# A change to a kernel

A Trainium2 kernel in Tile. Each change is traced through the code before it is run; then its result is given, and at the end why.

## The inputs

From the reference program:

~~~python
D_MODEL = 1024
BATCH = 1
SEQ = 128
DEPTH = 2
DEC_BATCH = 1
DEC_SEQ = 512
PAST_LEN = 256
GRID_W = 64
HEAD_DIM = 64
MIX_WIDTH = D_MODEL
DIFF_WIDTH = MIX_WIDTH // 2
GQA_WIDTH = MIX_WIDTH - DIFF_WIDTH
DIFF_HEADS = DIFF_WIDTH // (2 * HEAD_DIM)
GQA_Q_HEADS = GQA_WIDTH // HEAD_DIM
GQA_KV_HEADS = 2
GQA_REP = GQA_Q_HEADS // GQA_KV_HEADS
DIFF_QK_COLS = 2 * DIFF_HEADS * HEAD_DIM
DIFF_V_COLS = DIFF_HEADS * 2 * HEAD_DIM
GQA_Q_COLS = GQA_Q_HEADS * HEAD_DIM
GQA_KV_COLS = GQA_KV_HEADS * HEAD_DIM
IN_COLS = 2 * DIFF_QK_COLS + DIFF_V_COLS + GQA_Q_COLS + 2 * GQA_KV_COLS
IN_SPLITS = (DIFF_QK_COLS,
             2 * DIFF_QK_COLS,
             2 * DIFF_QK_COLS + DIFF_V_COLS,
             2 * DIFF_QK_COLS + DIFF_V_COLS + GQA_Q_COLS,
             2 * DIFF_QK_COLS + DIFF_V_COLS + GQA_Q_COLS + GQA_KV_COLS)
FFN_HIDDEN = ((8 * D_MODEL + 3 * 256 - 1) // (3 * 256)) * 256
Q_BLOCK = 128
ROPE_THETA = 10000.0
EPS = 1e-6
~~~

The reference program's inputs, by name, type and shape:

~~~text
x_prompt: float32 [1, 128, 1024]
x_sample: float32 [1, 512, 1024]
cache_diff_k: float32 [1, 2, 256, 4, 2, 64]
cache_diff_v: float32 [1, 2, 256, 4, 128]
cache_gqa_k: float32 [1, 2, 256, 2, 64]
cache_gqa_v: float32 [1, 2, 256, 2, 64]
c: float32 [1, 1024]
c_ctx: float32 [1024]
w_mod: float32 [2, 1024, 6144]
b_mod: float32 [2, 6144]
norm_attn: float32 [2, 1024]
w_in: float32 [2, 1024, 2304]
q_norm_a: float32 [2, 64]
k_norm_a: float32 [2, 64]
lambda_q1: float32 [2, 64]
lambda_k1: float32 [2, 64]
lambda_q2: float32 [2, 64]
lambda_k2: float32 [2, 64]
subln: float32 [2, 128]
q_norm_b: float32 [2, 64]
k_norm_b: float32 [2, 64]
w_out: float32 [2, 1024, 1024]
norm_ffn: float32 [2, 1024]
w_gate_up: float32 [2, 1024, 5632]
w_down: float32 [2, 2816, 1024]
~~~

## The kernel

This version passes the check below. Lines that stand in the diff are not repeated here, as marked.

~~~python
import math
import numpy as np
import concourse.bacc as bacc
import concourse.bass as bass
import concourse.tile as tile
from concourse import mybir
from concourse.bass_utils import run_bass_kernel_spmd
from concourse.masks import make_identity
F32 = mybir.dt.float32
F32R = mybir.dt.float32r
I32 = mybir.dt.int32
AF = mybir.ActivationFunctionType
ALU = mybir.AluOpType
AX = mybir.AxisListType
PSUM = bass.MemoryType.PSUM
P = 128
D = 1024
KC = D // P
DEPTH = 2
SEQ = 128
DEC = 512
NT = SEQ + DEC
NTILE = NT // P
PAST = 256
HID = 2816
GRID_W = 64
HD = 64
EPS = 1e-6
HALF = NT // 2
NKEY = DEC + SEQ + PAST
CTX0 = DEC
OLD0 = DEC + SEQ
PARTS = (8, 8, 6)
class Net:
    def __init__(self, nc, tc, ins, outs, pools):
        self.nc, self.tc, self.ins, self.outs = nc, tc, ins, outs
        self.sb, self.ps = pools
        self.flip = 0
# ... lines 39 to 49 stand in the diff
        if bias is None:
            nc.scalar.activation(hi, src, AF.Copy)
            nc.vector.tensor_tensor(lo, src, hi.bitcast(F32), ALU.subtract)
        else:
            nc.scalar.activation(hi, src, AF.Identity, bias=bias)
            nc.vector.scalar_tensor_tensor(lo, src, bias, hi.bitcast(F32), ALU.add, ALU.subtract)
    def rsqrt(self, out, src, scale, n):
        v = self.nc.vector
        a = self.t([P, 32], "rs_a", bufs=2)[:, :n]
        b = self.t([P, 32], "rs_b", bufs=2)[:, :n]
        c = self.t([P, 32], "rs_c", bufs=2)[:, :n]
        v.tensor_scalar(a, src, scale, EPS, ALU.mult, ALU.add)
        v.tensor_scalar(b.bitcast(I32), a.bitcast(I32), 1, None, ALU.logical_shift_right)
        v.tensor_scalar(c.bitcast(I32), b.bitcast(I32), -1, 0x5F3759DF, ALU.mult, ALU.add)
        for i in range(3):
            v.scalar_tensor_tensor(b, c, -0.5, a, ALU.mult, ALU.mult)
            v.tensor_tensor(b, b, c, ALU.mult)
            v.scalar_tensor_tensor(out if i == 2 else c, b, 1.5, c, ALU.add, ALU.mult)
    def setup(self):
        nc, ins = self.nc, self.ins
        self.ident = self.t([P, P], "ident")
        make_identity(nc, self.ident)
        self.ones = self.t([P, 1], "ones")
        nc.vector.memset(self.ones, 1.0)
        self.rope = self.t([P, 4, 2 * HD], "rope")
        self.rows = []
        for l in range(DEPTH):
            r = self.t([P, P], "rows", bufs=2)
            nc.vector.memset(r, 0.0)
            nc.sync.dma_start(r[0:48], ins["b_mod"][l].rearrange("(r c) -> r c", c=P))
            nc.sync.dma_start(r[48:56], ins["norm_attn"][l].rearrange("(r c) -> r c", c=P))
            nc.sync.dma_start(r[56:64], ins["norm_ffn"][l].rearrange("(r c) -> r c", c=P))
            nc.sync.dma_start(r[64:65], ins["subln"][l:l + 1])
            if l == 0:
                nc.sync.dma_start(r[72:80], ins["c"].rearrange("o (r c) -> (o r) c", c=P))
                nc.sync.dma_start(r[80:88], ins["c_ctx"].rearrange("(r c) -> r c", c=P))
            self.rows.append(r)
        self.vec, self.modT = [], []
        for l in range(DEPTH):
            pt = self.mm()
            nc.tensor.transpose(pt[:, 0:P], self.rows[l], self.ident)
            v = self.t([P, 96], "vec", bufs=2)
            nc.vector.tensor_copy(v, pt[:, 0:96])
            self.vec.append(v)
            self.modT.append(self.t([P, 48, 2], "modT", bufs=2))
        self.cT = self.t([P, KC, 32], "cT")
        nc.vector.memset(self.cT, 0.0)
        nc.scalar.activation(self.cT[:, :, 0], self.vec[0][:, 72:80], AF.Silu)
        nc.scalar.activation(self.cT[:, :, 1], self.vec[0][:, 80:88], AF.Silu)
    def setup_layers(self):
        nc, ins = self.nc, self.ins
        nc.sync.dma_start(self.rope, ins["rope"].rearrange("(t p) d -> p t d", p=P))
        self.gain, self.nlam = [], []
        for l in range(DEPTH):
            g = self.t([P, 4, HD], "gain", bufs=2)
            for i, n in enumerate(("q_norm_a", "k_norm_a", "q_norm_b", "k_norm_b")):
                nc.sync.dma_start(g[:, i], ins[n][l].partition_broadcast(P))
            lv = self.t([P, 4, HD], "P", bufs=3)
            for i, n in enumerate(("lambda_q1", "lambda_q2", "lambda_k1", "lambda_k2")):
                nc.sync.dma_start(lv[:, i], ins[n][l].partition_broadcast(P))
            for i in (0, 2):
                nc.vector.tensor_scalar(g[:, i], g[:, i], HD ** -0.5, None, ALU.mult)
            self.gain.append(g)
            s = self.t([P, 2], "lams", bufs=1)
            nc.vector.tensor_tensor(lv[:, 0:2], lv[:, 0:2], lv[:, 2:4], ALU.mult)
            nc.vector.tensor_reduce(s, lv[:, 0:2], AX.X, ALU.add)
            nc.scalar.activation(s, s, AF.Exp)
            lam = self.t([P, 1], "lam", bufs=2)
            init = 0.8 - 0.6 * math.exp(-0.3 * l)
            nc.vector.scalar_tensor_tensor(lam, s[:, 0:1], init, s[:, 1:2], ALU.add, ALU.subtract)
            self.nlam.append(lam)
            nc.vector.tensor_scalar(self.vec[l][:, 64:65], self.vec[l][:, 64:65], 1.0 - init, None, ALU.mult)
    def load_x(self):
        nc, ins = self.nc, self.ins
        self.xT = [self.t([P, NT], f"x{k}") for k in range(KC)]
        halves = {}
        for h in range(2):
            for t in range(NTILE):
                xt = self.t([P, 512], f"k{h * NTILE + t}")
                src = ins["x_prompt"][0] if t == 0 else ins["x_sample"][0, (t - 1) * P:t * P]
                nc.sync.dma_start(xt, src[:, h * 512:(h + 1) * 512])
# ... lines 131 to 152 stand in the diff
        for i in range(4):
            nc.tensor.transpose(pt[:, i * P:(i + 1) * P], m[:, i * P:(i + 1) * P], self.ident)
        for c in range(2):
            src = pt.rearrange("p (i j c) -> p j i c", i=4, j=4)[:, :, :, c]
# ... lines 157 to 162 stand in the diff
        self.ssq = self.t([P, NT], "PT", bufs=2)
    def stat_add(self, k):
        nc = self.nc
        if k == 0:
            nc.scalar.activation(self.ssq, self.xT[0], AF.Square)
        else:
            sq = self.t([P, NT], "P", bufs=3)
            nc.scalar.activation(sq, self.xT[k], AF.Square)
            nc.vector.tensor_tensor(self.ssq, self.ssq, sq, ALU.add)
    def scale_vec(self, l, which):
        nc = self.nc
        a = self.t([P, KC, 2], "A", bufs=2)
        off = 48 if which == 0 else 56
        mo = 8 if which == 0 else 32
        for c in range(2):
            nc.vector.scalar_tensor_tensor(a[:, :, c], self.modT[l][:, mo:mo + KC, c], 1.0,
                                           self.vec[l][:, off:off + KC], ALU.add, ALU.mult)
        return a
    def norm(self, l, which):
        nc = self.nc
        a = self.scale_vec(l, which)
        sh = 0 if which == 0 else 3
        st = self.mm()
        for t in range(NTILE):
# ... lines 187 to 193 stand in the diff
        hi = [self.t([P, NT], f"hi{k}", F32R) for k in range(KC)]
        lo = [self.t([P, NT], f"lo{k}", F32R) for k in range(KC)]
        segs = ((0, P, 1), (P, HALF, 0), (HALF, NT, 0))
        for s, e, c in segs:
            for k in range(KC):
                tmp = self.t([P, NT], "Q", bufs=6)[:, 0:e - s]
                nc.vector.scalar_tensor_tensor(tmp, self.xT[k][:, s:e], a[:, k, c:c + 1], rb[:, s:e],
                                               ALU.mult, ALU.mult)
                self.split(hi[k][:, s:e], lo[k][:, s:e], tmp, bias=self.m(l, sh, k, c))
        return hi, lo
    def wstream(self):
        ins = self.ins
        specs = []
        def rows(w):
            return lambda c0, n: lambda raw: [(raw[:, :, 0:n], w[:, c0:c0 + n].rearrange("(k p) c -> p k c", p=P))]
        for l in range(DEPTH):
            w = ins["w_in"][l]
            for b in self.blocks:
                c0 = b[1]
                key = ("in", l, c0)
                if b[0] == "qb":
                    r0 = b[2]
                    def load(raw, w=w, r0=r0):
                        out = []
                        for r in range(2):
                            for g in range(2):
                                c = 1536 + g * 256 + (r0 + r) * HD
                                out.append((raw[:, :, (2 * r + g) * HD:(2 * r + g + 1) * HD],
                                            w[:, c:c + HD].rearrange("(k p) c -> p k c", p=P)))
                        return out
                else:
                    load = rows(w)(c0, 256)
                for i in range(2):
                    specs.append((key, KC, load, (slice(4 * i, 4 * i + 4), slice(0, 256)), [4, 256]))
            w = ins["w_out"][l]
            for c0 in range(0, D, 256):
                def load(raw, w=w, c0=c0):
                    out = [(raw[:, 0:4, :], w[0:512, c0:c0 + 256].rearrange("(k p) c -> p k c", p=P))]
                    for g in range(2):
                        out.append((raw[g * 64:(g + 1) * 64, 4:8, :],
                                    w[512 + g * 256:512 + (g + 1) * 256, c0:c0 + 256].rearrange("(r p) c -> p r c", p=HD)))
                    return out
                for i in range(2):
                    specs.append((("out", l, c0), KC, load, (slice(0, KC), slice(i * P, (i + 1) * P)), [KC, P]))
            j0 = 0
            for n in PARTS:
                w = ins["w_gate_up"][l]
                for j in range(j0, j0 + n, 2):
                    for i in range(2):
                        for u in range(2):
                            c0 = u * HID + j * P
                            specs.append((("gu", l, c0), KC, rows(w)(c0, 256),
                                          (slice(0, KC), slice(i * P, (i + 1) * P)), [KC, P]))
                w = ins["w_down"][l][j0 * P:(j0 + n) * P]
                for c0 in range(0, D, 256):
                    for i in range(2):
                        specs.append((("dn", l, j0, c0), n, rows(w)(c0, 256),
                                      (slice(0, n), slice(i * P, (i + 1) * P)), [n, P]))
                j0 += n
        self.specs = specs
        self.raws, self.wt, self.pos, self.prepped, self.loaded = {}, {}, 0, 0, 0
    def w_load(self, upto):
        while self.loaded < min(upto, len(self.specs)):
            key, n, load, sl, shape = self.specs[self.loaded]
            if key not in self.raws:
                raw = self.t([P, 2048], "raw", bufs=2)
                v = raw.rearrange("p (k c) -> p k c", c=256)[:, 0:n]
                for dst, src in load(v):
                    self.nc.sync.dma_start(dst, src)
                self.raws[key] = v
            self.loaded += 1
    def w_prep(self, upto):
        upto = min(upto, len(self.specs))
        while self.prepped < upto:
            i = self.prepped
            self.w_load(i + 1)
            key, n, load, sl, shape = self.specs[i]
            src = self.raws[key][:, sl[0], sl[1]]
            hi = self.t([P, 1024], "whi", F32R, bufs=4).rearrange("p (k c) -> p k c", c=shape[1])[:, 0:shape[0]]
            lo = self.t([P, 1024], "wlo", F32R, bufs=4).rearrange("p (k c) -> p k c", c=shape[1])[:, 0:shape[0]]
            self.split(hi, lo, src)
            self.wt[i] = (hi, lo)
            self.prepped += 1
    def w_next(self, ahead=2):
        i = self.pos
        self.w_prep(i + 1 + ahead)
        self.pos += 1
        return self.wt.pop(i)
    def prod(self, out, pairs):
        n = len(pairs)
        for i, ((lh, ll), (rh, rl)) in enumerate(pairs):
            self.nc.tensor.matmul(out, lhsT=lh, rhs=rh, start=(i == 0), stop=False)
            self.nc.tensor.matmul(out, lhsT=lh, rhs=rl, start=False, stop=False)
            self.nc.tensor.matmul(out, lhsT=ll, rhs=rh, start=False, stop=(i == n - 1))
# ... lines 288 to 347 stand in the diff
        nc.vector.tensor_tensor(v, v, r.unsqueeze(3).broadcast_to([P, NTILE, 2, HD]), ALU.mult)
        f = d.rearrange("p t (h e) -> p (t h) e", e=HD)
        nc.gpsimd.tensor_tensor(f, f, self.gain[l][:, gi:gi + 1].broadcast_to([P, 2 * NTILE, HD]), ALU.mult)
        lat = v[:, 1:NTILE]
        tmp = self.t([P, 4, 2, HD], "PT", bufs=2)
        hh = HD // 2
        cos, sin = self.rope[:, :, 0:HD], self.rope[:, :, HD:2 * HD]
        for a in range(2):
            s = sin[:, :, a * hh:(a + 1) * hh].unsqueeze(2).broadcast_to([P, 4, 2, hh])
            nc.gpsimd.tensor_tensor(tmp[:, :, :, a * hh:(a + 1) * hh], lat[:, :, :, (1 - a) * hh:(2 - a) * hh], s,
                                    ALU.mult)
        nc.vector.tensor_tensor(lat, lat, cos.unsqueeze(2).broadcast_to([P, 4, 2, HD]), ALU.mult)
        nc.vector.tensor_tensor(lat, lat, tmp, ALU.add)
    def load_cache(self, l):
# ... lines 362 to 368 stand in the diff
        nc = self.nc
# ... lines 370 to 379 stand in the diff
        src = ps[:, 0:NKEY]
        nc.scalar.activation(ka[0:64], src[0:64], AF.Copy)
        nc.scalar.activation(kb[64:128], src[64:128], AF.Copy)
        nc.vector.tensor_tensor(ka[64:128], src[0:64], ka[0:64].bitcast(F32), ALU.subtract)
        nc.vector.tensor_tensor(kb[0:64], src[64:128], kb[64:128].bitcast(F32), ALU.subtract)
    def scores(self, Q, j, ks, t):
        nc = self.nc
        Qd, Ql = Q[j], Q[2]
        s = self.S()
# ... lines 389 to 418 stand in the diff
        src = ps[:, 0:NT]
        for j in range(2):
            half = src[64 * j:64 * j + 64]
            nc.scalar.activation(Q[j][64 * j:64 * j + 64], half, AF.Copy)
# ... lines 423 to 466 stand in the diff
        st = self.mm()
        for h in range(4):
            o = self.q[h].rearrange("p t c -> p (t c)")
            sq = self.t([P, NT], "P", bufs=3)
            nc.scalar.activation(sq, o, AF.Square)
            for t in range(NTILE):
                c = h * NTILE + t
                nc.tensor.matmul(st[:, c:c + 1], lhsT=sq[:, t * P:(t + 1) * P], rhs=self.ones, start=True, stop=True)
# ... lines 475 to 482 stand in the diff
                                 start=True, stop=True)
            nc.vector.scalar_tensor_tensor(o, o, self.vec[l][:, 64:65], rb[:, 0:NT], ALU.mult, ALU.mult)
            self.split(hi[h], lo[h], o)
    def residual(self, l, act, which, n, last):
        nc = self.nc
        hi, lo = act
        if last:
            self.stat_begin()
        for mb in range(KC):
            w = self.w_next()
            s, a0, a1 = self.acc2()
            for out, c in ((a0, 0), (a1, HALF)):
                self.prod(out, [((w[0][:, k], w[1][:, k]), (hi[k][:, c:c + HALF], lo[k][:, c:c + HALF]))
                                for k in range(n)])
            x = self.xT[mb]
            for b, e, c, src in ((0, P, 1, a0[:, 0:P]), (P, HALF, 0, a0[:, P:HALF]), (HALF, NT, 0, a1)):
                nc.vector.scalar_tensor_tensor(x[:, b:e], src, self.m(l, which, mb, c), x[:, b:e], ALU.mult, ALU.add)
            if last:
                self.stat_add(mb)
    def ffn(self, l, h):
        nc = self.nc
        hi, lo = h
        for pi, n in enumerate(PARTS):
            ahi = [None] * n
            alo = [None] * n
            for j in range(n):
                wg = self.w_next()
                g, g0, g1 = self.acc2()
                for out, c in ((g0, 0), (g1, HALF)):
                    self.prod(out, [((wg[0][:, k], wg[1][:, k]), (hi[k][:, c:c + HALF], lo[k][:, c:c + HALF]))
                                    for k in range(KC)])
                sg = self.t([P, 2, HALF], "P", bufs=3)
                nc.scalar.activation(sg, g.rearrange("p (t c) -> p t c", c=512)[:, :, 0:HALF], AF.Silu)
                wu = self.w_next()
                u, u0, u1 = self.acc2()
                for out, c in ((u0, 0), (u1, HALF)):
                    self.prod(out, [((wu[0][:, k], wu[1][:, k]), (hi[k][:, c:c + HALF], lo[k][:, c:c + HALF]))
                                    for k in range(KC)])
                nc.vector.tensor_tensor(sg, u.rearrange("p (t c) -> p t c", c=512)[:, :, 0:HALF], sg, ALU.mult)
                ahi[j] = self.t([P, NT], f"k{j}", F32R)
                alo[j] = self.t([P, NT], f"q{j}", F32R)
                self.split(ahi[j], alo[j], sg.rearrange("p t c -> p (t c)"))
            self.residual(l, (ahi, alo), 5, n, pi == len(PARTS) - 1 and l < DEPTH - 1)
# ... lines 526 to 532 stand in the diff
            src = ps[:, 0:NT].rearrange("p (t c) -> p t c", c=P)
            if k % 2:
                nc.vector.tensor_copy(o, src)
            else:
                nc.scalar.copy(o, src)
            nc.sync.dma_start(self.outs["yp"][0][:, k * P:(k + 1) * P], o[:, 0])
            nc.sync.dma_start(self.outs["ys"][0][:, k * P:(k + 1) * P].rearrange("(t p) c -> p t c", p=P), o[:, 1:])
    def run(self):
# ... lines 541 to 567 stand in the diff
        "subln", "q_norm_b", "k_norm_b", "w_out", "norm_ffn", "w_gate_up", "w_down")
_OUTS = (("yp", (1, SEQ, D)), ("ys", (1, DEC, D)), ("dk", (1, DEPTH, SEQ, 4, 2, HD)), ("dv", (1, DEPTH, SEQ, 4, 2 * HD)),
         ("gk", (1, DEPTH, SEQ, 2, HD)), ("gv", (1, DEPTH, SEQ, 2, HD)))
def rope_table():
    t = np.arange(DEC)
    freqs = np.float32(10000.0) ** (-np.arange(0, HD // 2, 2, dtype=np.float32) / np.float32(HD // 2))
    row = (t // GRID_W).astype(np.float32)[:, None] * freqs
    col = (t % GRID_W).astype(np.float32)[:, None] * freqs
    ang = np.concatenate([row, col], axis=-1).astype(np.float32)
    c, s = np.cos(ang), np.sin(ang)
    return np.ascontiguousarray(np.concatenate([c, c, -s, s], axis=-1).astype(np.float32))
def kernel(**inputs):
    nc = bacc.Bacc("TRN2", target_bir_lowering=False, num_devices=1, dynamic_dma_scratch_size=1024)
    arrays, ins, outs = {}, {}, {}
    for name in _INS + ("rope",):
        a = rope_table() if name == "rope" else np.ascontiguousarray(inputs[name])
        arrays["in_" + name] = a
        ins[name] = nc.dram_tensor("in_" + name, a.shape, mybir.dt.from_np(a.dtype), kind="ExternalInput").ap()
    for name, shape in _OUTS:
        outs[name] = nc.dram_tensor("out_" + name, shape, F32, kind="ExternalOutput").ap()
    with tile.TileContext(nc, schedule_with_timeline_sim=True) as tc:
        with tc.tile_pool(name="sb", bufs=1) as sb, tc.tile_pool(name="ps", bufs=1, space=PSUM) as ps:
            Net(nc, tc, ins, outs, (sb, ps)).run()
    r = run_bass_kernel_spmd(nc, [arrays], core_ids=[0])
    got = r.results[0]
    return tuple(got["out_" + name] for name, _ in _OUTS)
~~~

## The check

Each version is built for the chip and then run in the instruction-level simulator with its race detector on. The run must end, and the outputs must be finite and agree with the reference within bounds. A version can fail by a data race, a semaphore race, a deadlock, NaN or inf, wrong values, a read of memory that it has not written, or a refusal by the build. The simulator fills memory that was never written with NaN and refuses most reads of bytes that still belong to an earlier tile. Tile gives a tile its slot at its first write; tiles of one tag take their slots in the order in which the code first writes them, while other ready work may be reordered; a deadlock over slots is found when the kernel is built.

## Change 1, to the kernel above

~~~diff
--- before.py
+++ after.py
@@ -39,11 +39,16 @@
     def t(self, shape, tag, dt=F32, bufs=1):
         return self.sb.tile(shape, dt, tag=tag, name=tag, bufs=bufs)
     def S(self):
-        return self.ps.tile([P, 1024], F32, tag="S", name="S", bufs=3)
+        return self.ps.tile([P, 1024], F32, tag="S", name="S", bufs=2)
+    def T(self):
+        return self.ps.tile([P, 1024], F32, tag="T", name="T", bufs=1)
+    def ST(self):
+        self.flip = (self.flip + 1) % 3
+        return self.S() if self.flip else self.T()
     def mm(self):
         return self.ps.tile([P, 512], F32, tag="mm", name="mm", bufs=2)
     def acc2(self):
-        s = self.S()
+        s = self.ST()
         return s, s[:, 0:HALF], s[:, 512:512 + HALF]
     def split(self, hi, lo, src, bias=None):
         nc = self.nc
@@ -131,22 +136,34 @@
                 halves[h, t] = xt
         self.stat_begin()
         for k in range(KC):
-            ps = self.S()
+            ps = self.ST()
             for t in range(NTILE):
                 nc.tensor.transpose(ps[:, t * P:(t + 1) * P], halves[k // 4, t][:, (k % 4) * P:(k % 4 + 1) * P],
                                     self.ident)
             nc.vector.tensor_copy(self.xT[k], ps[:, 0:NT])
             self.stat_add(k)
-    def mod(self, l, g):
+    def mod(self, l, g, wide):
         nc = self.nc
         w = self.ins["w_mod"]
         acc = self.mm()
         for k in range(KC):
-            raw = self.t([P, 2048], "raw", bufs=2)
-            nc.sync.dma_start(raw, w[l, k * P:(k + 1) * P, g * 2048:(g + 1) * 2048])
+            src = w[l, k * P:(k + 1) * P, g * 2048:(g + 1) * 2048]
+            if wide and k % 2:
+                parts = [self.t([P, 1024], tag, bufs=4) for tag in ("whi", "wlo")]
+            else:
+                raw = self.t([P, 2048], "raw", bufs=2)
+                parts = [raw[:, 0:1024], raw[:, 1024:2048]]
+            if wide and k % 2:
+                for i in range(2):
+                    nc.sync.dma_start(parts[i], src[:, i * 1024:(i + 1) * 1024])
+            else:
+                nc.sync.dma_start(raw, src)
             for j in range(4):
-                nc.tensor.matmul(acc[32 * j:32 * j + 32, :], lhsT=self.cT[:, k, :], rhs=raw[:, j * 512:(j + 1) * 512],
+                nc.tensor.matmul(acc[32 * j:32 * j + 32, :], lhsT=self.cT[:, k, :],
+                                 rhs=parts[j // 2][:, (j % 2) * 512:(j % 2 + 1) * 512],
                                  start=(k == 0), stop=(k == KC - 1), tile_position=(0, 32 * j))
+            if k < KC - 1:
+                yield
         m = self.t([P, 512], "P", bufs=3)
         nc.vector.tensor_copy(m, acc)
         pt = self.mm()
@@ -157,6 +174,7 @@
             dst = self.modT[l][:, 16 * g:16 * g + 16, c].rearrange("p (j i) -> p j i", i=4)
             bias = self.vec[l][:, 16 * g:16 * g + 16].rearrange("p (j i) -> p j i", i=4)
             nc.vector.tensor_tensor(dst, src, bias, ALU.add)
+        yield
     def m(self, l, which, k, c):
         return self.modT[l][:, which * KC + k, c:c + 1]
     def stat_begin(self):
@@ -187,7 +205,7 @@
             nc.tensor.matmul(st[:, t:t + 1], lhsT=self.ssq[:, t * P:(t + 1) * P], rhs=self.ones, start=True, stop=True)
         r = self.t([P, NTILE], "rstd", bufs=2)
         self.rsqrt(r, st[:, 0:NTILE], 1.0 / D, NTILE)
-        rb = self.S()
+        rb = self.T()
         for t in range(NTILE):
             nc.tensor.matmul(rb[:, t * P:(t + 1) * P], lhsT=r[:, t:t + 1].broadcast_to([P, P]), rhs=self.ident,
                              start=True, stop=True)
@@ -288,60 +306,79 @@
     blocks = (("ka", 512, 0), ("ka", 768, 2), ("kv", 2048, 4), ("va", 1024, 0), ("va", 1280, 256),
               ("qa", 0, 0), ("qa", 256, 2), ("qb", 1536, 0), ("qb", 1792, 2))
     def project(self, l, h):
+        self.load_cache(l)
+        post, late = None, []
+        for i, block in enumerate(self.blocks):
+            done = self.project_block(l, h, block, i == len(self.blocks) - 1)
+            if post:
+                self.project_post(l, late, *post)
+            post = done
+        self.project_post(l, late, *post)
+        for f in late:
+            f()
+    def project_block(self, l, h, block, final):
+        nc = self.nc
+        hi, lo = h
+        kind, c0, arg = block
+        w = [self.w_next(0 if final else 2), self.w_next(0 if final else 2)]
+        dst = []
+        if kind in ("qa", "qb"):
+            pr0 = arg if kind == "qa" else arg + 4
+            dst = [self.t([P, NTILE, P], f"q{pr0 + i}") for i in range(2)]
+            self.q.update({pr0 + i: dst[i] for i in range(2)})
+        elif kind == "ka":
+            dst = [self.t([P, NTILE, P], "Q", bufs=6) for i in range(2)]
+        elif kind == "kv":
+            dst = [self.t([P, NTILE, P], "Q", bufs=6)]
+        nh = 2 * len(dst)
+        ss = self.t([P, NTILE * 4], "ss", bufs=2)[:, 0:NTILE * nh] if nh else None
+        for t0, nt in ((0, 2), (2, 2), (4, 1)):
+            ps = self.S() if nt == 2 else self.mm()
+            for i in range(nt):
+                tt = (t0 + i) * P
+                self.prod(ps[:, i * 512:i * 512 + 256],
+                          [((hi[k][:, tt:tt + P], lo[k][:, tt:tt + P]),
+                            (w[k // 4][0][:, k % 4], w[k // 4][1][:, k % 4])) for k in range(KC)])
+            pv = ps.rearrange("p (t c) -> p t c", c=512)[:, 0:nt]
+            if kind == "va":
+                nc.scalar.activation(self.V[:, t0:t0 + nt, arg:arg + 256], pv[:, :, 0:256], AF.Copy)
+                continue
+            for i, d in enumerate(dst):
+                nc.scalar.activation(d[:, t0:t0 + nt, :], pv[:, :, i * P:(i + 1) * P], AF.Copy)
+            if kind == "kv":
+                nc.scalar.activation(self.V[:, t0:t0 + nt, 512:640], pv[:, :, P:2 * P], AF.Copy)
+            sq = self.t([P, 2, 256], "P", bufs=3)[:, 0:nt, 0:nh * HD]
+            nc.scalar.activation(sq, pv[:, :, 0:nh * HD], AF.Square)
+            nc.vector.tensor_reduce(ss.rearrange("p (t h) -> p t h", t=NTILE)[:, t0:t0 + nt],
+                                    sq.rearrange("p t (h d) -> p t h d", d=HD), AX.X, ALU.add)
+        return kind, arg, dst, ss
+    def project_post(self, l, late, kind, arg, dst, ss):
         nc, outs = self.nc, self.outs
-        hi, lo = h
-        self.load_cache(l)
-        for kind, c0, arg in self.blocks:
-            w = [self.w_next(), self.w_next()]
-            if kind in ("qa", "qb"):
-                pr0 = arg if kind == "qa" else arg + 4
-                dst = [self.t([P, NTILE, P], f"q{pr0 + i}") for i in range(2)]
-                self.q.update({pr0 + i: dst[i] for i in range(2)})
-            elif kind == "ka":
-                dst = [self.t([P, NTILE, P], "Q", bufs=6) for i in range(2)]
+        for f in late:
+            f()
+        late.clear()
+        if kind == "va":
+            if arg:
+                late.append(lambda: nc.sync.dma_start(outs["dv"][0, l].rearrange("s h d -> s (h d)"),
+                                                      self.V[:, 0, 0:512]))
+            return
+        nh = 2 * len(dst)
+        r = self.t([P, NTILE * 4], "rq", bufs=2)[:, 0:NTILE * nh]
+        self.rsqrt(r, ss, 1.0 / HD, NTILE * nh)
+        r = r.rearrange("p (t h) -> p t h", t=NTILE)
+        gi = {"qa": 0, "ka": 1, "qb": 2, "kv": 3}[kind]
+        for i, d in enumerate(dst):
+            self.finish_heads(l, d, r[:, :, 2 * i:2 * i + 2], gi)
+            pr = arg + i
+            if kind == "ka":
+                late.append(lambda d=d, pr=pr: nc.sync.dma_start(
+                    outs["dk"][0, l, :, pr].rearrange("s c d -> s (c d)"), d[:, 0]))
             elif kind == "kv":
-                dst = [self.t([P, NTILE, P], "Q", bufs=6)]
-            nh = 0 if kind == "va" else 2 * len(dst)
-            ns = NTILE * max(nh, 1)
-            ss = self.t([P, NTILE * 4], "ss", bufs=2)[:, 0:ns]
-            ssv = ss.rearrange("p (t h) -> p t h", t=NTILE)
-            for t0, nt in ((0, 2), (2, 2), (4, 1)):
-                ps = self.S()
-                for i in range(nt):
-                    tt = (t0 + i) * P
-                    self.prod(ps[:, i * 512:i * 512 + 256],
-                              [((hi[k][:, tt:tt + P], lo[k][:, tt:tt + P]),
-                                (w[k // 4][0][:, k % 4], w[k // 4][1][:, k % 4])) for k in range(KC)])
-                pv = ps.rearrange("p (t c) -> p t c", c=512)[:, 0:nt]
-                if kind == "va":
-                    nc.scalar.activation(self.V[:, t0:t0 + nt, arg:arg + 256], pv[:, :, 0:256], AF.Copy)
-                    continue
-                for i, d in enumerate(dst):
-                    nc.scalar.activation(d[:, t0:t0 + nt, :], pv[:, :, i * P:(i + 1) * P], AF.Copy)
-                if kind == "kv":
-                    nc.scalar.activation(self.V[:, t0:t0 + nt, 512:640], pv[:, :, P:2 * P], AF.Copy)
-                sq = self.t([P, 2, 256], "P", bufs=3)[:, 0:nt, 0:nh * HD]
-                nc.scalar.activation(sq, pv[:, :, 0:nh * HD], AF.Square)
-                nc.vector.tensor_reduce(ssv[:, t0:t0 + nt], sq.rearrange("p t (h d) -> p t h d", d=HD),
-                                        AX.X, ALU.add)
-            if kind == "va":
-                if arg:
-                    nc.sync.dma_start(outs["dv"][0, l].rearrange("s h d -> s (h d)"), self.V[:, 0, 0:512])
-                continue
-            r = self.t([P, NTILE * 4], "rq", bufs=2)[:, 0:ns]
-            self.rsqrt(r, ss, 1.0 / HD, ns)
-            r = r.rearrange("p (t h) -> p t h", t=NTILE)
-            gi = {"qa": 0, "ka": 1, "qb": 2, "kv": 3}[kind]
-            for i, d in enumerate(dst):
-                self.finish_heads(l, d, r[:, :, 2 * i:2 * i + 2], gi)
-                if kind in ("ka", "kv"):
-                    pr = arg + i
-                    if kind == "ka":
-                        nc.sync.dma_start(outs["dk"][0, l, :, pr].rearrange("s c d -> s (c d)"), d[:, 0])
-                    else:
-                        nc.sync.dma_start(outs["gk"][0, l].rearrange("s h d -> s (h d)"), d[:, 0])
-                        nc.sync.dma_start(outs["gv"][0, l].rearrange("s h d -> s (h d)"), self.V[:, 0, 512:640])
-                    self.stack_keys(l, pr, d)
+                late.append(lambda d=d: nc.sync.dma_start(outs["gk"][0, l].rearrange("s h d -> s (h d)"), d[:, 0]))
+                late.append(lambda: nc.sync.dma_start(outs["gv"][0, l].rearrange("s h d -> s (h d)"),
+                                                      self.V[:, 0, 512:640]))
+            if kind in ("ka", "kv"):
+                self.stack_keys(l, pr, d)
     def finish_heads(self, l, d, r, gi):
         nc = self.nc
         v = d.rearrange("p t (h e) -> p t h e", e=HD)
@@ -362,7 +399,12 @@
         nc, ins = self.nc, self.ins
         self.q = {}
         self.V = self.t([P, NTILE + 2, 640], "V")
-        self.ks = {}
+        self.ks, self.ck = {}, {}
+        for pr in range(5):
+            ck = self.t([P, 2, P], f"q{pr + 3}")
+            old = ins["cache_diff_k"][0, l, :, pr] if pr < 4 else ins["cache_gqa_k"][0, l]
+            nc.sync.dma_start(ck, old.rearrange("(t p) a d -> p t (a d)", p=P))
+            self.ck[pr] = ck
         nc.sync.dma_start(self.V[:, NTILE:, 0:512], ins["cache_diff_v"][0, l].rearrange("(t p) h d -> p t (h d)", p=P))
         nc.sync.dma_start(self.V[:, NTILE:, 512:640], ins["cache_gqa_v"][0, l].rearrange("(t p) h d -> p t (h d)", p=P))
     def stack_keys(self, l, pr, d):
@@ -370,10 +412,8 @@
         ka = self.t([P, NKEY], f"k{2 * pr}", F32R)
         kb = self.t([P, NKEY], f"k{2 * pr + 1}", F32R)
         self.ks[pr] = (ka, kb)
-        ck = self.t([P, 2, P], "ck", bufs=2)
-        old = self.ins["cache_diff_k"][0, l, :, pr] if pr < 4 else self.ins["cache_gqa_k"][0, l]
-        nc.sync.dma_start(ck, old.rearrange("(t p) a d -> p t (a d)", p=P))
-        ps = self.S()
+        ck = self.ck[pr]
+        ps = self.T()
         tiles = [d[:, t] for t in range(1, NTILE)] + [d[:, 0]] + [ck[:, t] for t in range(2)]
         for i, src in enumerate(tiles):
             nc.tensor.transpose(ps[:, i * P:(i + 1) * P], src, self.ident)
@@ -389,30 +429,22 @@
         n = P if t == 0 else DEC + PAST
         cols = slice(t * P, (t + 1) * P)
         regs = ((0, P, CTX0),) if t == 0 else ((0, DEC, 0), (DEC, DEC + PAST, OLD0))
+        kk = ks[j]
         for a, b, k0 in regs:
-            kk = ks[j]
             nc.tensor.matmul(s[:, a:b], lhsT=Qd[:, cols], rhs=kk[:, k0:k0 + b - a], start=True, stop=False)
             nc.tensor.matmul(s[:, a:b], lhsT=Ql[64 * j:64 * j + 64, cols], rhs=kk[64 * j:64 * j + 64, k0:k0 + b - a],
                              start=False, stop=True)
         mx = self.t([P, 1], "mx", bufs=4)
         nc.vector.tensor_reduce(mx, s[:, 0:n], AX.X, ALU.max, negate=True)
-        p = self.t([P, DEC + PAST], "P", bufs=3)[:, 0:n]
+        p = self.t([P, 1024], "whi", bufs=4)[:, 0:n]
         den = self.t([P, 1], "den", bufs=4)
         nc.scalar.activation(p, s[:, 0:n], AF.Exp, bias=mx, accum_out=den)
         r = self.t([P, 1], "rden", bufs=4)
         nc.vector.reciprocal(r, den)
-        return p, r, n
-    def flip_weights(self, p, n):
-        nc = self.nc
-        ps = self.S()
-        for i in range(n // P):
-            nc.tensor.transpose(ps[:, i * P:(i + 1) * P], p[:, i * P:(i + 1) * P], self.ident)
-        pt = self.t([P, DEC + PAST], "PT", bufs=2)[:, 0:n]
-        nc.scalar.activation(pt, ps[:, 0:n], AF.Copy)
-        return pt
+        return p, r
     def stack_queries(self, pr):
         nc = self.nc
-        ps = self.S()
+        ps = self.T()
         for t in range(NTILE):
             nc.tensor.transpose(ps[:, t * P:(t + 1) * P], self.q[pr][:, t], self.ident)
         Q = [self.t([P, NT], "Q", F32R, bufs=6) for _ in range(3)]
@@ -423,44 +455,80 @@
             nc.scalar.activation(Q[j][64 - 64 * j:128 - 64 * j], half, AF.Copy)
             nc.vector.tensor_tensor(Q[2][64 * j:64 * j + 64], half, Q[j][64 * j:64 * j + 64].bitcast(F32), ALU.subtract)
         return Q
-    def attend(self, l, pr, mix):
+    def weights(self, l, isA, num):
+        nc = self.nc
+        (p0, r0), (p1, r1) = num
+        if isA:
+            nc.gpsimd.tensor_scalar(p1, p1, r1, self.nlam[l], ALU.mult, ALU.mult)
+            nc.vector.scalar_tensor_tensor(p0, p0, r0, p1, ALU.mult, ALU.subtract)
+            return [p0]
+        nc.gpsimd.tensor_scalar(p0, p0, r0, 1.0, ALU.mult, ALU.mult)
+        nc.gpsimd.tensor_scalar(p1, p1, r1, 1.0, ALU.mult, ALU.mult)
+        return [p0, p1]
+    def mix_values(self, l, pr, t, num, mix):
         nc = self.nc
         isA = pr < 4
-        Q = self.stack_queries(pr)
-        ks = self.ks[pr if isA else 4]
-        o = None
-        for t in (1, 2, 3, 4, 0):
-            vi = [0] if t == 0 else list(range(1, NTILE + 2))
-            p0, r0, n = self.scores(Q, 0, ks, t)
-            p1, r1, n = self.scores(Q, 1, ks, t)
-            if t in (0, 1):
-                o = self.mm()
-            oc = slice(0, P) if t == 0 else slice((t - 1) * P, t * P)
+        vi = [0] if t == 0 else list(range(1, NTILE + 2))
+        n = len(vi) * P
+        pts = []
+        for j, p in enumerate(self.weights(l, isA, num)):
+            if t or not j:
+                ps = self.T()
+            c0 = 0 if t else j * P
+            for i in range(len(vi)):
+                nc.tensor.transpose(ps[:, c0 + i * P:c0 + (i + 1) * P], p[:, i * P:(i + 1) * P], self.ident)
+            pt = self.t([P, 1024], "wlo", bufs=4)[:, 0:n]
+            nc.scalar.activation(pt, ps[:, c0:c0 + n], AF.Copy)
+            pts.append(pt)
+        if t == 1:
+            self.o = self.mm()
+        o = self.o[:, (t - 1) * P:t * P] if t else ps[:, 512:512 + P]
+        for i, v in enumerate(vi):
+            first, last = i == 0, i == len(vi) - 1
             if isA:
-                nc.gpsimd.tensor_scalar(p1, p1, r1, self.nlam[l], ALU.mult, ALU.mult)
-                nc.vector.scalar_tensor_tensor(p0, p0, r0, p1, ALU.mult, ALU.subtract)
-                pt = self.flip_weights(p0, n)
-                for i, v in enumerate(vi):
-                    nc.tensor.matmul(o[:, oc], lhsT=self.V[:, v, pr * P:(pr + 1) * P], rhs=pt[:, i * P:(i + 1) * P],
-                                     start=(i == 0), stop=(i == len(vi) - 1))
+                nc.tensor.matmul(o, lhsT=self.V[:, v, pr * P:(pr + 1) * P], rhs=pts[0][:, i * P:(i + 1) * P],
+                                 start=first, stop=last)
             else:
-                nc.gpsimd.tensor_scalar(p0, p0, r0, 1.0, ALU.mult, ALU.mult)
-                nc.gpsimd.tensor_scalar(p1, p1, r1, 1.0, ALU.mult, ALU.mult)
-                pts = [self.flip_weights(p0, n), self.flip_weights(p1, n)]
-                for i, v in enumerate(vi):
-                    for j in range(2):
-                        nc.tensor.matmul(o[64 * j:64 * j + 64, oc], lhsT=self.V[:, v, 512 + 64 * j:576 + 64 * j],
-                                         rhs=pts[j][:, i * P:(i + 1) * P],
-                                         start=(i == 0), stop=(i == len(vi) - 1), tile_position=(0, 64 * j))
-            if t in (0, 4):
-                cols = slice(0, P) if t == 0 else slice(P, NT)
-                src = o[:, 0:P] if t == 0 else o
-                if isA:
-                    od = self.q[pr].rearrange("p t c -> p (t c)")
-                    nc.vector.tensor_copy(od[:, cols], src)
-                else:
-                    hi, lo = mix
-                    self.split(hi[pr][:, cols], lo[pr][:, cols], src)
+                for j in range(2):
+                    nc.tensor.matmul(o[64 * j:64 * j + 64], lhsT=self.V[:, v, 512 + 64 * j:576 + 64 * j],
+                                     rhs=pts[j][:, i * P:(i + 1) * P], start=first, stop=last,
+                                     tile_position=(0, 64 * j))
+        if t in (0, 4):
+            cols = slice(P, NT) if t else slice(0, P)
+            src = self.o if t else o
+            if isA:
+                nc.vector.tensor_copy(self.q[pr].rearrange("p t c -> p (t c)")[:, cols], src)
+            else:
+                self.split(mix[0][pr][:, cols], mix[1][pr][:, cols], src)
+    def attention(self, l):
+        mix = ([self.t([P, NT], f"hi{k}", F32R) for k in range(KC)],
+               [self.t([P, NT], f"lo{k}", F32R) for k in range(KC)])
+        units = [(pr, t) for pr in range(8) for t in (1, 2, 3, 4, 0)]
+        side = [self.mod(l, 1, False), self.mod(l, 2, False)]
+        if l + 1 < DEPTH:
+            side.append(self.mod(l + 1, 0, False))
+        norm = self.subln(l, mix)
+        Q = {0: self.stack_queries(0)}
+        queue = []
+        for u, (pr, t) in enumerate(units):
+            ks = self.ks[pr if pr < 4 else 4]
+            queue.append((pr, t, [self.scores(Q[pr], j, ks, t) for j in range(2)]))
+            if t == 3 and pr < 7:
+                Q[pr + 1] = self.stack_queries(pr + 1)
+            if len(queue) > 1:
+                a, b, num = queue.pop(0)
+                self.mix_values(l, a, b, num, mix)
+            if u >= 21:
+                next(norm, None)
+            while side:
+                if next(side[0], self) is not self:
+                    break
+                side.pop(0)
+            if not side and u > 32:
+                self.w_load(self.pos + 4)
+        a, b, num = queue.pop(0)
+        self.mix_values(l, a, b, num, mix)
+        return mix
     def subln(self, l, mix):
         nc = self.nc
         hi, lo = mix
@@ -475,8 +543,9 @@
         r = self.t([P, 4 * NTILE], "rsub", bufs=1)
         self.rsqrt(r, st[:, 0:4 * NTILE], 1.0 / P, 4 * NTILE)
         for h in range(4):
+            yield
             o = self.q[h].rearrange("p t c -> p (t c)")
-            rb = self.S()
+            rb = self.T()
             for t in range(NTILE):
                 c = h * NTILE + t
                 nc.tensor.matmul(rb[:, t * P:(t + 1) * P], lhsT=r[:, c:c + 1].broadcast_to([P, P]), rhs=self.ident,
@@ -526,7 +595,7 @@
     def store(self):
         nc = self.nc
         for k in range(KC):
-            ps = self.S()
+            ps = self.ST()
             for t in range(NTILE):
                 nc.tensor.transpose(ps[:, t * P:(t + 1) * P], self.xT[k][:, t * P:(t + 1) * P], self.ident)
             o = self.t([P, NTILE, P], "Q", bufs=6)
@@ -541,27 +610,15 @@
         self.wstream()
         self.setup()
         self.load_x()
-        self.mod(0, 0)
+        for _ in self.mod(0, 0, True):
+            pass
         self.setup_layers()
         for l in range(DEPTH):
             self.w_prep(self.pos + 2)
-            h = self.norm(l, 0)
-            self.project(l, h)
-            mix = ([self.t([P, NT], f"hi{k}", F32R) for k in range(KC)],
-                   [self.t([P, NT], f"lo{k}", F32R) for k in range(KC)])
-            for pr in range(8):
-                self.attend(l, pr, mix)
-                if pr == 0:
-                    self.mod(l, 1)
-                elif pr == 2:
-                    self.mod(l, 2)
-                elif pr == 4:
-                    self.subln(l, mix)
-                    if l + 1 < DEPTH:
-                        self.mod(l + 1, 0)
+            self.project(l, self.norm(l, 0))
+            mix = self.attention(l)
             self.residual(l, mix, 2, KC, True)
-            h = self.norm(l, 1)
-            self.ffn(l, h)
+            self.ffn(l, self.norm(l, 1))
         self.store()
 _INS = ("x_prompt", "x_sample", "cache_diff_k", "cache_diff_v", "cache_gqa_k", "cache_gqa_v", "c", "c_ctx", "w_mod",
         "b_mod", "norm_attn", "w_in", "q_norm_a", "k_norm_a", "lambda_q1", "lambda_k1", "lambda_q2", "lambda_k2",
~~~

### Trace

1. The diff, hunk by hunk.
 - `S` goes from 3 to 2 buffers. New tag `T` has 1, and `ST()` rotates between them. `acc2`, `load_x` and `store` use `ST`.
 - `mod` becomes a generator, one `k` chunk per `next`. With `wide`, odd chunks load into `whi`/`wlo`.
 - `norm`'s `rb`, `stack_keys`, `stack_queries` and `subln`'s `rb` take `T`.
 - `project` is split into a block part and a post part, with deferred stores in `late`. The last block preps no weights ahead.
 - `load_cache` puts the cached keys in tags `q3`..`q7`; tag `ck` goes.
 - `scores` puts `p` in `whi`. `mix_values` puts `pt` in `wlo`, and `o` in `mm` or, for t = 0, in `T`.
 - `attention` interleaves units, the `mod` chunks, `subln` steps and raw loads.
 - `subln` becomes a generator. `run` follows.

2. PSUM space. `S` is 2 × 4 KiB (4 banks), `T` is 4 KiB (2 banks), and `mm` is 2 × 2 KiB (2 banks). The sum is 8 banks, which the Trainium skill gives as the whole of a partition's PSUM. It fits exactly.

3. `mod` with `wide`. `parts` are two 1024-column tiles, `rhs=parts[j // 2][:, (j % 2) * 512:...]`, so j = 0..3 reads columns 0, 512, 1024 and 1536 of `src`. The DMAs write both halves before the matmuls. Names and ranges match the old `raw[:, j * 512:...]`.

4. Are prepped weights still in `whi`/`wlo` when attention claims them? At block b, `pos` is 2b, and the second `w_next(2)` preps up to 2b + 4. After block 7, 18 specs are prepped. The last block calls `w_next(0)` twice, so no more are prepped. Its matmuls are the last readers, and all four slots of each tag free up.

5. `p` tiles. Unit 0 writes two `whi` tiles, and unit 1 two more, which makes four. `queue.pop(0)` then mixes unit 0 and frees two before unit 2 writes. The ring of 4 is enough.

6. Cached keys. `ck[0]` sits in `q3` and is read by `stack_keys` for pr 0. `q3` is next claimed by the block `("qa", 256, 2)`, which comes after every key block in the code. `ck[4]` in `q7` is read in `kv`'s post, before the last `qb`. The bytes are written by `load_cache` before any of this.

7. `late` and tag `Q`. The stores of `ka` hold two `Q` slots until the next post runs `for f in late`. Two `ka` blocks and one `kv` hold five of six. The first `stack_queries` comes after `late` is drained, so this closes.

8. The schedule of `side` in layer 0. A generator gives a yield for k = 0..6 and one at its end, eight in all. `next(side[0], self)` returns `None` on a yield, which breaks the loop; on exhaustion it returns `self`, which pops and starts the next. So `mod(0,1)` runs at u = 0..7, `mod(0,2)` at u = 8..15, and `mod(1,0)` at u = 16..23. Its `acc = self.mm()` is first written at u = 16 and its last read, `nc.vector.tensor_copy(m, acc)`, stands at u = 23.

9. The `mm` ring (2 slots), early trips. At u = 0 `acc` takes a slot, and at u = 1 the mix of unit 0 (t = 1) takes `self.o`. That `o` is read out at u = 4. At u = 6 the next `o` is taken. At u = 7 the copy frees `acc`, and `pt` takes its place. No third live tile appears.

10. The `mm` ring at u = 16 to 21. At u = 16 unit 15 (pr 3, t = 1) takes an `o`, then `acc` of `mod(1,0)` takes the other slot. That `o` is read out at u = 19. At u = 21 unit 20 (pr 4, t = 1) is mixed: `if t == 1: self.o = self.mm()`. Both slots are now held. Then `if u >= 21: next(norm, None)` starts `subln`, whose `st = self.mm()` is a third live tile. Can either holder be released without `st`?

11. Release through `o` of pr 4. It needs the t = 4 mix, at u = 24. That needs `T`, which has one slot with first writes in code order. At u = 22 `subln` resumes after its first `yield` and writes `rb = self.T()` from `r`, which comes from `st`. The t = 3 mix at u = 23 takes `T` after `rb`, and so does the t = 4 mix. This route waits on `st`.

12. Release through `acc`. Chunks k = 5, 6 and 7 at u = 21..23 are independent of `st`; the scheduler may issue them past the blocked matmul, so they do not close the route. The copy needs `m = self.t([P, 512], "P", bufs=3)`. Who holds tag `P`? At u = 21 `subln` writes `sq = self.t([P, NT], "P", bufs=3)` for h = 0, 1, 2 and 3, each read by `nc.tensor.matmul(st[:, c:c + 1], lhsT=sq[...])`. Those matmuls cannot write `st`, as it has no slot. So `sq` of h = 0, 1 and 2 fill the three `P` slots and stay. `sq` of h = 3 waits for a slot, and `m`, written later in the code under the same tag, waits behind it.

13. Could another `P` user free a slot? `scores` no longer uses `P` (it uses `whi`), and `project`'s and the earlier `mod`'s `P` tiles have been read by then. Three slots held by `sq` is the whole ring. The cycle is closed: `st` → `acc`'s copy → `m` → `sq` 3 → `sq` 0's matmuls → `st`. The other branch, `o` → `T` → `rb` → `st`, joins the same cycle. The old code ran `subln` after `attend(l, 4, mix)`, with no `mod` accumulator open, so its `st` found a slot.

14. Remaining places. For t = 0 the transposes use columns 0..255 of `ps` and `o` columns 512..639, a different bank of the same tile. The `gpsimd` operations of `weights` touch only SBUF. For l = 1 only two `mod`s run and end at u = 15, so the cycle is confined to layer 0.

15. Forecast. The three-way demand on `mm` at u = 21 in layer 0 holds on every schedule that keeps the first-write order within a tag, and the `P` ring and the single `T` block both ways out. The build should report a slot deadlock before any value is computed. No earlier fault was found.

Verdict before the run: it deadlocks (chance of passing: 6 in 100).

### Result

The version deadlocked.

~~~text
DeadlockException: Deadlock detected!
Tile V_8894 (needed by I-8905, InstDMACopy from kernel.py::408) is waiting for a slot of tag 'V' (without tag= or offset=, a tile's tag is its name) of pool 'sb' (bufs=1); all of that tag's slots are held by V_462.
Tile P_3196 (needed by I-3197, InstActivation from kernel.py::539) is waiting for a slot of tag 'P' (without tag= or offset=, a tile's tag is its name) of pool 'sb' (bufs=3); all of that tag's slots are held by P_3175, P_3182, P_3189.
Tile mm_3174 (needed by I-3177, InstMatmult from kernel.py::542) is waiting for a slot of tag 'mm' (without tag= or offset=, a tile's tag is its name) of pool 'ps' (bufs=2); all of that tag's slots are held by mm_2919, mm_3161.
Tile raw_4419 (needed by I-4420, InstDMACopy from kernel.py::280) is waiting for a slot of tag 'raw' (without tag= or offset=, a tile's tag is its name) of pool 'sb' (bufs=2); all of that tag's slots are held by raw_3959, raw_3963.
Tile whi_3396 (needed by I-3398, InstActivation from kernel.py::441) is waiting for a slot of tag 'whi' (without tag= or offset=, a tile's tag is its name) of pool 'sb' (bufs=4); all of that tag's slots are held by whi_3232, whi_3244, whi_3318, whi_3330.
Tile S_3454 (needed by I-3455, InstMatmult from kernel.py::434) is waiting for a slot of tag 'S' (without tag= or offset=, a tile's tag is its name) of pool 'ps' (bufs=2); all of that tag's slots are held by S_3391, S_3401.
If the tiles on a line above must be live at the same time, raise bufs= for their tag or give some of them another tag.
  line 645, in kernel: with tile.TileContext(nc, schedule_with_timeline_sim=True) as tc:
~~~

## Trying a fix

Steps 10 to 13 found it: `mm_3174` is `st`; its holders `mm_2919` and `mm_3161` are `acc` and `o`; `P_3196` is the fourth `sq` behind `P_3175`, `P_3182` and `P_3189`. `subln` must start after `side` has closed its accumulator.

~~~diff
--- before.py
+++ after.py
@@ -519,5 +519,5 @@
                 a, b, num = queue.pop(0)
                 self.mix_values(l, a, b, num, mix)
-            if u >= 21:
+            if not side and u >= 21:
                 next(norm, None)
             while side:
~~~

In layer 0 `side` empties at u = 24, so `subln` steps at u = 25 to 29, before u = 39. Pair 4's `o` is read out at u = 24, and the next `o` comes at u = 26. In layer 1 `subln` still starts at u = 21, with only `o` held. No tile is added. A race or another deadlock hidden behind the first is the remaining risk, and a modest one. Chance of passing: 88 in 100.

The patched version passed the check.

The run confirms that the later start of `subln` lets the build finish and the outputs pass; the patched version was not run on a chip. It cures the fault: `acc` is copied out before `st` is written. "`subln` must start after `side` has closed its accumulator" is too strong, since a home for `m` outside tag `P` would also free `acc`. Given up is `subln`'s overlap with `mod(1, 0)` in layer 0.

## Why change 1 failed

The deciding rule comes from the build: tiles of one tag get their slots in the order of their first writes, so a later tile cannot pass an earlier one that waits, even when its own work is ready. Before the change the loop was protected by its order: `subln` ran after pair 4's last read and before `mod(l + 1, 0)` opened an accumulator.

On a chip. The build stops while the instructions are being ordered, so no program exists and nothing reaches a chip.

The trace in hindsight. The forecast was right, by the real cause; steps 10 to 13 decided it, and they hold.

The message bears out the waits on `mm` and `P`. Step 11's wait on `T` is not printed; the `whi` and `S` lines fit units stalled behind it, and the `V` line fits layer 1 waiting for layer 0. The pass of the patched version contradicts none of the clean checks in steps 4 to 7 and 14.

To carry over. When work is turned into interleaved generators, count for each tag the tiles live at the point where a new one is first written, and follow each holder's release through the other tags it needs, in written order; here `mm` with 2 buffers led into `P` with 3.
